# A change to a kernel

A Trainium2 kernel in raw Bass. Each change is traced through the code before it is run; then its result is given, and at the end why.

## The inputs

From the reference program:

~~~python
D_MODEL = 1024
BATCH = 1
SEQ = 256
DEPTH = 2
N_HEADS = 16
HEAD_DIM = D_MODEL // N_HEADS
D_FF = ((8 * D_MODEL // 3 + 127) // 128) * 128
CONV_WIDTH = 3
Q_BLOCK = 128
N_MIXERS = 2
N_MOD = 6
RMS_EPS = 1e-6
N_SB_LAYERS = (DEPTH + 1) // 2
N_FOX_LAYERS = DEPTH // 2
GRID_W = 64
CTX_LEN = 256
N_MIXERS_2 = 4
NORM_EPS = 1e-6
ROPE_THETA = 10000.0
HEAD_DIM_2 = 64
BLOCK = 128
NEG_INF = -1e30
DIFF_HEADS = D_MODEL // (2 * HEAD_DIM_2)
DIFF_V_DIM = 2 * HEAD_DIM_2
DIFF_QK_WIDTH = 2 * DIFF_HEADS * HEAD_DIM_2
DIFF_V_WIDTH = DIFF_HEADS * DIFF_V_DIM
SHORT_CONV_W = 3
WIN_Q_HEADS = D_MODEL // HEAD_DIM_2
WIN_KV_HEADS = 4
WIN_GROUP = WIN_Q_HEADS // WIN_KV_HEADS
WINDOW = 128
SPAN = BLOCK + 2 * WINDOW
CONF_CONV_W = 31
D_FF_2 = -(-(8 * D_MODEL) // (3 * 256)) * 256
_drawn_inputs = setup_inputs
def setup_inputs(seed=0):
    out = dict(first_inputs(seed))
    for name, value in second_inputs(seed + 1).items():
        if name != "x":
            out[name + "_2"] = value
    return out
def setup_inputs(seed=0):
    import zlib
    import numpy as np
    out = dict(_drawn_inputs(seed))
    spreads = {}
    factors = {'g_ffn_post': 2.685,
     'b_conv': 6.979,
     'norm2_2': 3.083,
     'diff_q_norm_2': 8.0,
     'diff_k_norm_2': 8.0,
     'diff_lam_q1_2': 64.0,
     'diff_lam_k1_2': 64.0,
     'diff_lam_q2_2': 8.0,
     'diff_lam_k2_2': 8.0,
     'diff_subln_2': 5.291}
    for name, (base, spread) in spreads.items():
        noise = np.random.default_rng([zlib.crc32(name.encode()), seed]).standard_normal(out[name].shape)
        drawn = base * np.exp(spread * noise) if base else spread * noise
        out[name] = jnp.asarray(drawn.astype(out[name].dtype))
    for name, factor in factors.items():
        out[name] = (out[name] * factor).astype(out[name].dtype)
    return out
~~~

## The kernel

This version passes the check below. Parts that the changes do not touch are left out, as marked.

~~~python
import numpy as np
from contextlib import ExitStack
import concourse.bass as bass
from concourse import mybir
D, S, FF, H, P = 1024, 256, 2816, 16, 128
KT, FT = D // P, FF // P
EPS = 1e-6
NRAW, NSPL = 4, 6
LAYERS = 4
LAM_INIT = 0.8 - 0.6 * float(np.exp(-0.3 * 0))
NEG = -1e30
SM = {}
def _layout():
    at = 0
    for name, n in [("c", 8), ("c2", 8), ("cc", 8)] + [(f"g{l}{k}", 8) for l in range(4) for k in "af"] + \
            [(f"b{l}{p}", 8) for l in range(4) for p in (0, 1, 3, 4)] + \
            [(f"wc{l}{k}", FT) for l in range(2) for k in range(3)] + [(f"bc{l}", FT) for l in range(2)] + \
            [(f"sc{k}", 8) for k in range(3)] + [("bf", 1)]:
        SM[name] = (at, n)
        at += n
    return at
NSM = _layout()
class Queue:
    def __init__(self, eng, sem):
        self.eng, self.sem, self.n, self.seen = eng, sem, 0, {}
    def wait(self, *tokens):
        for sem, value in tokens:
            if self.seen.get(sem.name, 0) < value:
                self.eng.wait_ge(sem, value)
                self.seen[sem.name] = value
    def do(self, f, *tokens):
        self.wait(*tokens)
        self.n += 1
        f(self.eng).then_inc(self.sem, 1)
        return self.sem, self.n
    def quiet(self, f, *tokens):
        self.wait(*tokens)
        f(self.eng)
    def dma(self, f, sem, value, *tokens):
        self.wait(*tokens)
        f(self.eng).then_inc(sem, 16)
        return sem, value
class Slots:
    def __init__(self, items):
        self.items, self.at, self.readers = items, 0, [()] * len(items)
    def take(self):
        i = self.at % len(self.items)
        self.at += 1
        readers, self.readers[i] = self.readers[i], None
        assert readers is not None, "a buffer is taken before it is free"
        return i, self.items[i], readers
    def free(self, i, *tokens):
        self.readers[i] = tokens
def build(nc, A, out):
    f32, f32r = mybir.dt.float32, mybir.dt.float32r
    ALU, ACT, AX = mybir.AluOpType, mybir.ActivationFunctionType, mybir.AxisListType
    stack = ExitStack()
    with stack:
        def sb(name, shape, dt=f32):
            return stack.enter_context(nc.sbuf_tensor(name, shape, dt))
        with nc.sbuf_tensor("att", [P, 10240], f32) as att, nc.sbuf_tensor("oHL", [P, 2, KT, S], f32r) as oHL:
            pass
        aHL = sb("aHL", [P, 2, FT, S], f32r)
        sb("fill", [P, 14336 - 2 * FT * S], f32)
        raw = sb("raw", [P, NRAW, 2048])
        whi = sb("whi", [P, NSPL, 1024], f32r)
        wlo = sb("wlo", [P, NSPL, 1024], f32r)
        x = sb("x", [P, 2, D])
        hHL = sb("hHL", [P, 2, KT, S], f32r)
        gtb = sb("gtb", [P, 2, D])
        acc = sb("acc", [P, 2, D])
        xn = sb("xn", [P, 2, D])
        tmpt = sb("tmp", [P, 7, 512])
        sm = sb("sm", [P, NSM])
        modc = sb("modc", [P, 6, 8])
        ccol = sb("ccol", [P, 3, 8])
        ident = sb("ident", [P, P])
        ones = sb("ones", [P, P])
        tri_ge = sb("tri_ge", [P, P])
        tri_le = sb("tri_le", [P, P])
# ... lines 81 to 86 left out
        mat = stack.enter_context(nc.psum_tensor("mat", [P, 8, 512], f32))
        sem = lambda n: stack.enter_context(nc.semaphore(n))
        PE, AC, DV, PO, SP = (Queue(e, sem(n)) for e, n in (
            (nc.tensor, "s_pe"), (nc.scalar, "s_act"), (nc.vector, "s_dve"), (nc.gpsimd, "s_pool"), (nc.sync, "s_sp")))
        s_raw = [sem(f"s_raw{i}") for i in range(NRAW)]
        s_in = [sem(f"s_in{i}") for i in range(8)]
        s_out = sem("s_out")
        aH, aL = aHL[:, 0], aHL[:, 1]
        hH, hL = hHL[:, 0], hHL[:, 1]
        oH, oL = oHL[:, 0], oHL[:, 1]
        bank_readers = [() for _ in range(8)]
        tmp = Slots([tmpt[:, i, :] for i in range(7)])
        last_att = [()]
        last_o = [()]
        last_a = [()]
        def bank(b):
            return mat[:, b, :]
        class Banks:
            def __init__(self, ids):
                self.ids, self.at = ids, 0
            def take(self):
                b = self.ids[self.at % len(self.ids)]
                self.at += 1
                return b
        ring = Banks([4, 5, 7])
        def load(dst, src, i):
            return SP.dma(lambda e: e.dma_start(dst, src), s_in[i], 16)
        t_sm = load(sm[:, :], A["smalls"], 0)
        m0 = DV.do(lambda e: e.memset(ident[:, :], 0.0))
        m1 = DV.do(lambda e: e.memset(ones[:, :], 1.0))
        m2 = DV.do(lambda e: e.memset(phalf[:, :], -0.5))
        k0 = PO.do(lambda e: e.affine_select(out=ident[:, :], in_=ident[:, :], compare_op=ALU.not_equal, fill=1.0,
                                             base=0, pattern=[[-1, P]], channel_multiplier=1), m0, m1, m2)
        k1 = PO.do(lambda e: e.affine_select(out=tri_ge[:, :], in_=ones[:, :], compare_op=ALU.is_ge, fill=0.0,
                                             base=0, pattern=[[-1, P]], channel_multiplier=1))
        k2 = PO.do(lambda e: e.affine_select(out=tri_le[:, :], in_=ones[:, :], compare_op=ALU.is_ge, fill=0.0,
                                             base=0, pattern=[[1, P]], channel_multiplier=-1))
        t_const = k2
        one_row = ones[0:H, 0:1].to_broadcast([H, S])
        def strict_mask(l_tokens):
            return PO.do(lambda e: e.affine_select(out=msk[:, :], in_=ones[:, :], compare_op=ALU.is_gt, fill=0.0,
                                                   base=0, pattern=[[1, P]], channel_multiplier=-1), *l_tokens)
        t_c = AC.do(lambda e: e.activation(ccol[:, :, :], sm[:, 0:24].rearrange("p (a b) -> p a b", a=3), ACT.Silu), t_sm)
        nraw = [0]
        raw_free = [()] * NRAW
        def fetch(src):
            i = nraw[0] % NRAW
            v = 16 * (nraw[0] // NRAW + 1)
            nraw[0] += 1
            while raw_free[i] is None:
                pending.pop(0)[1]()
            free, raw_free[i] = raw_free[i], None
            dst = raw[:, i, 0:src.shape[-1]]
            return i, SP.dma(lambda e: e.dma_start(dst, src), s_raw[i], v, *free)
        wseq = []
        for l in range(LAYERS):
# ... lines 143 to 161 left out
        def split_half():
# ... lines 163 to 168 left out
            if half == 0:
                part[0] = fetch(A[name][c])
            i, t = part[0]
            nsplit[0] += 1
            if name == "wfg" and half:
                ready.append((s, *ready[-1][1:]))
                return
            src = raw[:, i, 1024 * half:1024 * half + 1024]
            free, split_free[s] = split_free[s], None
            assert free is not None, "a slot is split into before TensorE has done with it"
            hi = AC.do(lambda e: e.activation(whi[:, s, :], src, ACT.Copy), t, *free)
            lo = DV.do(lambda e: e.tensor_tensor(out=wlo[:, s, :], in0=src, in1=whi[:, s, :].bitcast(f32),
                                                 op=ALU.subtract), t, hi, *free)
            if half or name == "wfg":
                raw_free[i] = (lo,)
            ready.append((s, hi, lo, name))
        nused = [0]
        def half_chunk(name):
            s, hi, lo, got = ready[nused[0]]
            assert got == name, (got, name)
            nused[0] += 1
            PE.wait(hi, lo)
            return s, whi[:, s, :], wlo[:, s, :]
        def used(s, token):
            split_free[s] = (token,)
        modq = [(l, p, i) for l in range(LAYERS) for p in range(6) for i in range(4)]
        nmod = [0]
        acc_free = [(), ()]
        pending = []
        modt = {}
        gfree = [(), ()]
        cfree = []
        def mod_step():
            if nmod[0] == len(modq):
                return
            l, p, q = modq[nmod[0]]
            nmod[0] += 1
            i, t = fetch(A["mod%d" % l][4 * p + q])
            accs = [(0, 0 if l < 2 else 1), (1, 2)] if l == 2 and p < 2 else [(p % 2, 0 if l < 2 else 1)]
            last = None
            for a, c in accs:
                while q == 0 and acc_free[a] is None:
                    pending.pop(0)[1]()
                for j in range(2):
                    kt = 2 * q + j
                    src = raw[:, i, 1024 * j:1024 * j + 1024]
                    cs = ccol[:, c, kt:kt + 1]
                    if kt == 0:
                        last = DV.do(lambda e, src=src, cs=cs, a=a: e.tensor_scalar(acc[:, a, :], src, cs, None, ALU.mult),
                                     t, t_c, *acc_free[a])
                    else:
                        last = DV.do(lambda e, src=src, cs=cs, a=a: e.scalar_tensor_tensor(
                            out=acc[:, a, :], in0=src, scalar=cs, in1=acc[:, a, :], op0=ALU.mult, op1=ALU.add),
                            t, acct[a])
                    acct[a] = last
            raw_free[i] = (last,)
            if q == 3:
                for a, c in accs:
                    acc_free[a] = None
                if p in (2, 5):
                    gi, gtok = fetch(A["gb"][2 * l + (p == 5):2 * l + (p == 5) + 1, :].to_broadcast([P, 2048]))
                    gate_rows(l, p, accs[0][0], gi, gtok)
                else:
                    for a, c in accs:
                        columns(l, p, a, int(c == 2))
        acct = [None, None]
        def later(l, p, f):
            pending.append(((l, p), f))
        def idle():
            pass
        def columns(l, p, a, ctx):
            b, t_acc, o = 6, acct[a], SM[f"b{l}{p}"][0]
            row = (4 if ctx else 0 if p < 3 else 2) + (p in (1, 4))
            def products():
                PE.wait(t_acc, m1, *bank_readers[b])
                for k in range(8):
                    f = lambda e, k=k: e.matmul(bank(b)[:, k:k + 1], acc[:, a, k * P:k * P + P], ones[:, 0:1],
                                                start=True, stop=True)
                    t = PE.do(f) if k == 7 else PE.quiet(f)
                acc_free[a] = (t,)
            def finish():
                t1 = DV.do(lambda e: e.tensor_tensor(out=modc[:, row, :], in0=bank(b)[:, 0:8], in1=sm[:, o:o + 8],
                                                     op=ALU.add), *acc_free[a], t_sm, *cfree)
                del cfree[:]
                bank_readers[b] = (t1,)
                if p in (1, 4):
                    o2, _ = SM[f"g{l}" + ("a" if p == 1 else "f")]
                    t1 = DV.do(lambda e: e.scalar_tensor_tensor(out=modc[:, row, :], in0=modc[:, row, :], scalar=1.0,
                                                                in1=sm[:, o2:o2 + 8], op0=ALU.add, op1=ALU.mult), t1)
                modt[(l, p, ctx)] = t1
            for f in (idle, idle, products, finish):
                later(l, p, f)
        def gate_rows(l, p, a, gi, gtok):
            g, b, t_acc, tm = int(p == 5), 6, acct[a], [None]
            def product(c):
                tm[0] = PE.do(lambda e: e.matmul(bank(b), ones[:, :], acc[:, a, c], start=True, stop=True),
                              t_acc, m1, *bank_readers[b])
                if c.start:
                    acc_free[a] = (tm[0],)
            def finish(c):
                t1 = DV.do(lambda e: e.tensor_tensor(out=gtb[:, g, c], in0=bank(b), in1=raw[:, gi, c], op=ALU.add),
                           tm[0], gtok, *gfree[g])
                bank_readers[b] = (t1,)
                if l < 2:
                    c2 = slice(1024 + c.start, 1024 + c.stop)
                    t1 = DV.do(lambda e: e.tensor_tensor(out=gtb[:, g, c], in0=gtb[:, g, c], in1=raw[:, gi, c2],
                                                         op=ALU.mult), t1, gtok)
                if c.start:
                    raw_free[gi] = (t1,)
                    modt[(l, p, 0)] = t1
            c0, c1 = slice(0, 512), slice(512, 1024)
            for f in (idle, idle, lambda: product(c0), lambda: finish(c0), idle, lambda: product(c1),
                      lambda: finish(c1)):
                later(l, p, f)
        mod_debt = [0.0]
        def mods(rate, upto):
            mod_debt[0] += rate
            while mod_debt[0] >= 1.0:
                mod_debt[0] -= 1.0
                if nmod[0] < len(modq) and modq[nmod[0]][:2] <= upto:
                    mod_step()
                if pending:
                    pending.pop(0)[1]()
        def mods_through(l, p):
            while nmod[0] < len(modq) and modq[nmod[0]][:2] <= (l, p):
                mod_step()
            while pending and pending[0][0] <= (l, p):
                pending.pop(0)[1]()
        stn = [0]
        def cols(n):
            if stn[0] + n > 64:
                stn[0] = 0
            stn[0] += n
            return st[:, stn[0] - n:stn[0]]
        def rstd(ss, n, width, t):
            a = PO.do(lambda e: e.tensor_scalar(ss, ss, 1.0 / n, EPS, ALU.mult, ALU.add), t)
            return PO.do(lambda e: e.tensor_tensor(out=ss, in0=ss, in1=phalf[:, 0:width], op=ALU.pow), a, m2)
        xn_free = [(), ()]
        def norm_rows(src, tsrc):
            tx = []
            for t in range(2):
                ss = cols(1)
                a = AC.do(lambda e: e.activation(xn[:, t, :], src[:, t, :], ACT.Square, accum_out=ss), tsrc[t], *xn_free[t])
                r = rstd(ss, D, 1, a)
                tx.append(DV.do(lambda e: e.tensor_scalar(xn[:, t, :], src[:, t, :], ss, None, ALU.mult), r))
            return tx
        def norm_T(tx, row, dstH, dstL, tmod, wr):
            last = []
            for k2_ in range(4):
                b = ring.take()
                PE.wait(tx[0], t_const, *bank_readers[b])
                for t in range(2):
                    for j in range(2):
                        PE.wait(tx[t])
# ... lines 323 to 326 left out
                        else:
                            PE.quiet(f)
                i, tm, fr = tmp.take()
                for j in range(2):
                    kt = 2 * k2_ + j
                    o = tm[:, 256 * j:256 * j + 256]
                    g, h = modc[:, row + 1, kt:kt + 1], modc[:, row, kt:kt + 1]
                    if k2_ % 2:
                        e1 = AC.do(lambda e: e.activation(o, bank(b)[:, 256 * j:256 * j + 256], ACT.Identity,
                                                          bias=h, scale=g), pt, *fr, *tmod)
                    else:
                        e1 = DV.do(lambda e: e.tensor_scalar(o, bank(b)[:, 256 * j:256 * j + 256], g, h,
                                                             ALU.mult, ALU.add), pt, *fr, *tmod)
                bank_readers[b] = (e1,)
                cfree.append(e1)
                last += [split_T(tm.rearrange("p (a b) -> p a b", a=2), e1, dstH[:, 2 * k2_:2 * k2_ + 2, :],
                                 dstL[:, 2 * k2_:2 * k2_ + 2, :], wr)] * 2
                tmp.free(i, *last[-1])
            xn_free[0] = xn_free[1] = (pt,)
            return last
        def split_T(src, t, dh, dl, wr):
            a = AC.do(lambda e: e.activation(dh, src, ACT.Copy), t, *wr)
            b = DV.do(lambda e: e.tensor_tensor(out=dl, in0=src, in1=dh.bitcast(f32), op=ALU.subtract), a, *wr)
            return a, b
        def featmajor(name, th, sH, sL, tiles=2, between=None):
# ... lines 352 to 405 left out
        def post(l, g, t_mm, tgt):
            tx = []
            for t in range(2):
                flat = mat[:, 2 * t:2 * t + 2, :]
                xv = xn[:, t, :].rearrange("p (a b) -> p a b", a=2)
                gv = gtb[:, g, :].rearrange("p (a b) -> p a b", a=2)
                if l < 2:
                    ss = cols(1)
# ... lines 414 to 417 left out
                else:
                    b = DV.do(lambda e: e.tensor_tensor(out=xv, in0=flat, in1=gv, op=ALU.mult), t_mm[t], *tgt, *xn_free[t])
                c = DV.do(lambda e: e.tensor_tensor(out=x[:, t, :], in0=x[:, t, :], in1=xn[:, t, :], op=ALU.add), b)
                bank_readers[2 * t] = bank_readers[2 * t + 1] = (b,)
                xn_free[t] = (c,)
                tx.append(c)
            gfree[g] = (b,)
            return tx
        tx0 = SP.dma(lambda e: e.dma_start(x[:, :, :], A["x"].rearrange("o (t p) d -> p (o t) d", p=P)), s_in[1], 16)
        tx = [tx0, tx0]
        qT = att[:, 0:2048].rearrange("p (k t) -> p k t", k=8)
# ... lines 429 to 434 left out
        MOD_RATE = {0: (0.8, 0.4), 1: (0.6, 0.4), 2: (0.7, 0.4), 3: (0.8, 0.0)}
        def value_product(l, th):
# ... lines 437 to 444 left out
            for tt in range(2):
                dst = v01[:, tt, :].rearrange("p (a b) -> p a b", a=2)
                tv.append(AC.do(lambda e: e.activation(dst, mat[:, 2 * tt:2 * tt + 2, :], ACT.Copy), toks[tt],
                                *last_att[0], *last_a[0]))
                bank_readers[2 * tt] = bank_readers[2 * tt + 1] = (tv[-1],)
            split_half()
            return tv
        def qk_products(l, th, start_attention):
            tq, tk = [], []
            gen = None
            for j in range(4):
                for n, (dst, lst) in enumerate(((qT, tq), (kT, tk))):
                    def between():
                        split_half()
                        if gen:
                            next(gen)
                    b, t = featmajor("qkv%d" % l, th, hH, hL, between=between)
                    d = dst[:, 2 * j:2 * j + 2, :]
                    src = bank(b).rearrange("p (a b) -> p a b", a=2)
                    if n == 0:
                        e1 = AC.do(lambda e: e.activation(d, src, ACT.Copy, scale=0.125), t, *last_att[0], *last_a[0])
                    else:
                        e1 = DV.do(lambda e: e.tensor_copy(d, src), t, *last_att[0], *last_a[0])
                    bank_readers[b] = (e1,)
                    lst.append(e1)
# ... lines 470 to 478 left out
        def values_out(h, aT, ta, tv):
# ... lines 480 to 484 left out
            vh = [v01[:, i, 64 * h:64 * h + 64] for i in range(2)]
            PE.quiet(lambda e: e.matmul(ob[hp:hp + 64, 0:128], vh[0], aT[:, 0:128], start=True, stop=True))
            PE.quiet(lambda e: e.matmul(ob[hp:hp + 64, 128:256], vh[0], aT[:, 128:256], start=True, stop=False))
            t = PE.do(lambda e: e.matmul(ob[hp:hp + 64, 128:256], vh[1], aT[:, 256:384], start=False, stop=True))
            if h % 2:
                i, y, fr = tmp.take()
                e1 = AC.do(lambda e: e.activation(y[:, 0:256], ob, ACT.Copy), t, *fr)
                bank_readers[5] = (e1,)
                last = split_T(y[:, 0:256], e1, oH[:, ht, :], oL[:, ht, :], (*last_o[0], *last_a[0]))
                tmp.free(i, *last)
                o_tok[0].append(last)
            return t
        o_tok = [()]
        def pipeline(stages, n):
            state = [dict() for _ in range(n)]
            for step in range(n + len(stages) - 1):
                for s_ in range(len(stages) - 1, -1, -1):
                    i = step - s_
                    if 0 <= i < n and stages[s_]:
                        stages[s_](i, state[i])
                yield
        def stick_breaking(tq, tk, tv):
            slots = Slots(att_slots)
            zb, rb = Banks([0, 1]), Banks([2, 3])
            tmask = strict_mask((m1,))
            def scores(h, o):
                hp, ht = 64 * (h % 2), h // 2
                b = zb.take()
                q, k = qT[hp:hp + 64, ht, :], kT[hp:hp + 64, ht, :]
                PE.wait(tq[ht // 2], tk[ht // 2], *bank_readers[b])
                PE.quiet(lambda e: e.matmul(bank(b)[:, 0:256], k[:, 0:128], q[:, 0:256], start=True, stop=True))
                t = PE.do(lambda e: e.matmul(bank(b)[:, 256:384], k[:, 128:256], q[:, 128:256], start=True, stop=True))
                i, z, fr = slots.take()
                o["zi"], o["z"] = i, z
                o["tz"] = AC.do(lambda e: e.activation(z, bank(b)[:, 0:384], ACT.Copy), t, *fr)
                bank_readers[b] = (o["tz"],)
                i2, w, fr2 = slots.take()
                a = DV.do(lambda e: e.scalar_tensor_tensor(out=w, in0=z, scalar=-1.0, in1=z, op0=ALU.mult, op1=ALU.max), o["tz"], *fr2)
                a = AC.do(lambda e: e.activation(w, w, ACT.Exp, scale=-1.0), a)
                a = AC.do(lambda e: e.activation(w, w, ACT.Ln, bias=1.0), a)
                o["wi"], o["w"], o["tw"] = i2, w, a
            def softplus(h, o):
                z, w = o["z"], o["w"]
                a = DV.do(lambda e: e.scalar_tensor_tensor(out=w, in0=z, scalar=0.0, in1=w, op0=ALU.max, op1=ALU.add), o["tw"])
                wd = w.rearrange("p (n t) -> p n t", n=3)[:, 0::2, :]
                o["tw"] = PO.do(lambda e: e.tensor_tensor(out=wd, in0=wd, in1=msk[:, :].unsqueeze(1).to_broadcast([P, 2, P]),
                                                          op=ALU.mult), a, tmask)
            def sums(h, o):
                b = rb.take()
                w, z = o["w"], o["z"]
                PE.wait(o["tw"], t_const, *bank_readers[b])
                PE.quiet(lambda e: e.matmul(bank(b)[:, 0:128], tri_ge[:, :], w[:, 0:128], start=True, stop=True))
                PE.quiet(lambda e: e.matmul(bank(b)[:, 128:256], tri_ge[:, :], w[:, 128:256], start=True, stop=False))
                PE.quiet(lambda e: e.matmul(bank(b)[:, 128:256], ones[:, :], w[:, 256:384], start=False, stop=True))
                t = PE.do(lambda e: e.matmul(bank(b)[:, 256:384], tri_ge[:, :], w[:, 256:384], start=True, stop=True))
                d = DV.do(lambda e: e.tensor_tensor(out=w, in0=z, in1=bank(b)[:, 0:384], op=ALU.subtract), t)
                bank_readers[b] = (d,)
                slots.free(o["zi"], d)
                wd = w.rearrange("p (n t) -> p n t", n=3)[:, 0::2, :]
                d = PO.do(lambda e: e.affine_select(out=wd, in_=wd, compare_op=ALU.is_gt, fill=NEG, base=0,
                                                    pattern=[[0, 2], [1, P]], channel_multiplier=-1), d)
                o["ta"] = AC.do(lambda e: e.activation(w, w, ACT.Exp), d)
            def values(h, o):
                t = values_out(h, o["w"], (o["ta"],), tv)
                slots.free(o["wi"], t)
                last_att[0] = (t,)
            return pipeline([scores, softplus, None, sums, None, values], H)
        def forgetting(tq, tk, tv, tcum):
            slots = Slots(att_slots)
            sbk, tbk = Banks([0, 1]), Banks([2, 3])
            a = PO.do(lambda e: e.tensor_scalar(msk[:, :], ones[:, :], -1.0, None, ALU.add), *last_att[0])
            tmask = PO.do(lambda e: e.affine_select(out=msk[:, :], in_=msk[:, :], compare_op=ALU.is_ge, fill=NEG,
                                                    base=0, pattern=[[-1, P]], channel_multiplier=1), a)
            def scores(h, o):
                hp, ht = 64 * (h % 2), h // 2
                b = sbk.take()
                q, k = qT[hp:hp + 64, ht, :], kT[hp:hp + 64, ht, :]
                eh = ident[0:H, h:h + 1].to_broadcast([H, P])
                PE.wait(tq[ht // 2], tk[ht // 2], tmask, tcum, t_const, *bank_readers[b])
                for c, t0, s0 in ((0, 0, 0), (128, 128, 0), (256, 128, 128)):
                    dst = bank(b)[:, c:c + P]
                    PE.quiet(lambda e: e.matmul(dst, q[:, t0:t0 + P], k[:, s0:s0 + P], start=True, stop=False))
                    f = lambda e: e.matmul(dst, eh, ncum[:, s0:s0 + P], start=False, stop=(c == 128))
                    PE.quiet(f)
                    if c != 128:
                        f2 = lambda e: e.matmul(dst, ident[:, :], msk[:, :], start=False, stop=True)
                        t = PE.do(f2) if c == 256 else PE.quiet(f2)
                nm, rs = cols(2), cols(2)
                a = DV.do(lambda e: e.tensor_reduce(nm[:, 0:1], bank(b)[:, 0:128], AX.X, ALU.max, negate=True), t)
                a = DV.do(lambda e: e.tensor_reduce(nm[:, 1:2], bank(b)[:, 128:384], AX.X, ALU.max, negate=True), t)
                i, p, fr = slots.take()
                a2 = AC.do(lambda e: e.activation(p[:, 0:128], bank(b)[:, 0:128], ACT.Exp, bias=nm[:, 0:1],
                                                  accum_out=rs[:, 0:1]), a, *fr)
                a2 = AC.do(lambda e: e.activation(p[:, 128:384], bank(b)[:, 128:384], ACT.Exp, bias=nm[:, 1:2],
                                                  accum_out=rs[:, 1:2]), a)
                bank_readers[b] = (a2,)
                o.update(p=p, pi=i, rs=rs, t=a2)
            def normalise(h, o):
                p, rs = o["p"], o["rs"]
                a = DV.do(lambda e: e.reciprocal(rs, rs), o["t"])
                DV.do(lambda e: e.tensor_scalar(p[:, 0:128], p[:, 0:128], rs[:, 0:1], None, ALU.mult), a)
                o["t"] = DV.do(lambda e: e.tensor_scalar(p[:, 128:384], p[:, 128:384], rs[:, 1:2], None, ALU.mult), a)
            def turn(h, o):
                p = o["p"]
                b = tbk.take()
                PE.wait(o["t"], *bank_readers[b])
                for c in (0, 128):
                    PE.quiet(lambda e, c=c: e.transpose(bank(b)[:, c:c + P], p[:, c:c + P], ident[:, :]))
                t = PE.do(lambda e: e.transpose(bank(b)[:, 256:384], p[:, 256:384], ident[:, :]))
                slots.free(o["pi"], t)
                i, w, fr = slots.take()
                o["w"], o["wi"] = w, i
                o["ta"] = DV.do(lambda e: e.tensor_copy(w, bank(b)[:, 0:384]), t, *fr)
                bank_readers[b] = (o["ta"],)
            def values(h, o):
                t = values_out(h, o["w"], (o["ta"],), tv)
                slots.free(o["wi"], t)
                last_att[0] = (t,)
            return pipeline([scores, normalise, None, turn, None, values], H)
        def forget_logits(th):
# ... lines 605 to 607 left out
            split_half()
            i2, w2, f2 = tmp.take()
            z, y = w2[0:H, 0:256], w2[0:H, 256:512]
            bf = sm[0:H, SM["bf"][0]:SM["bf"][0] + 1]
            a = DV.do(lambda e: e.tensor_scalar(z, bank(b)[0:H, 0:256], bf, None, ALU.add), tp, *f2)
            bank_readers[b] = (a,)
            d = DV.do(lambda e: e.scalar_tensor_tensor(out=y, in0=z, scalar=-1.0, in1=z, op0=ALU.mult, op1=ALU.max), a)
            d = AC.do(lambda e: e.activation(y, y, ACT.Exp, scale=-1.0), d)
            d = AC.do(lambda e: e.activation(y, y, ACT.Ln, bias=1.0), d)
            g = DV.do(lambda e: e.scalar_tensor_tensor(out=z, in0=z, scalar=0.0, in1=y, op0=ALU.min, op1=ALU.subtract), d)
            r = DV.do(lambda e: e.tensor_tensor_scan(out=y, data0=one_row, data1=z, initial=0.0, op0=ALU.mult,
                                                     op1=ALU.subtract), g, m1)
            r = DV.do(lambda e: e.tensor_copy(ncum[:, :], y), r)
            tmp.free(i2, r)
            return r
        def out_product(name, th, nch, sH, sL, rate, upto):
            for i in range(nch):
                t = tokmajor(name, th, sH, sL, 2 * nch, i)
                if i < nch - 1:
                    split_half()
                    split_half()
                    mods(rate, upto)
            return t
        def differential(th, tmod):
            i0, tb, f0 = tmp.take()
            t_tab = SP.dma(lambda e: e.dma_start(tb, A["rope"]), s_in[4], 16, *f0)
            i1, gb_, f1 = tmp.take()
            t_g = SP.dma(lambda e: e.dma_start(gb_[:, 0:256], A["qkg"].to_broadcast([P, 256])), s_in[5], 16, *f1)
            tv_ = tb[:, 0:256].rearrange("p (c t d) -> p c t d", c=2, t=2)
            gv_ = gb_[:, 0:256].rearrange("p (n c d) -> p n c d", n=2, c=2)
            tr = []
            for n in range(2):
                for c in range(2):
                    tr.append(DV.do(lambda e, n=n, c=c: e.scalar_tensor_tensor(
                        out=rope[:, 2 * n + c, :, :], in0=tv_[:, c], scalar=(0.125 if n == 0 else 1.0),
                        in1=gv_[:, n, c].unsqueeze(1).to_broadcast([P, 2, 64]), op0=ALU.mult, op1=ALU.mult), t_tab, t_g))
            tkg = DV.do(lambda e: e.tensor_copy(kgt[:, :], gv_[:, 1, 0]), t_g)
            tr.append(tkg)
            tmp.free(i0, *tr)
            tmp.free(i1, *tr)
            tc = None
            cx = att[:, 8192:10240].rearrange("p (t d) -> p t d", t=2)
            tcx = SP.dma(lambda e: e.dma_start(cx, A["ctx"].rearrange("o (t p) d -> p (o t) d", p=P)), s_in[6], 16,
                         *last_att[0], *last_a[0])
            kgain = kgt[:, :]
# ... lines 653 to 701 left out
        def head_norm(kind, half, t, b, tp):
            if kind == 2:
                e1 = AC.do(lambda e: e.activation(v2[:, t, 512 * half:512 * half + 512], bank(b), ACT.Copy), tp,
                           *last_att[0], *last_a[0], xn_free[0][0])
                bank_readers[b] = (e1,)
                tqk["v"].append(e1)
                return None
            i, y, fr = tmp.take()
            ss = cols(8)
            a = AC.do(lambda e: e.activation(y, bank(b), ACT.Square), tp, *fr)
            a = DV.do(lambda e: e.tensor_reduce(ss, y.rearrange("p (h d) -> p h d", h=8), AX.X, ALU.add), a)
            return i, y, ss, rstd(ss, 64, 8, a)
        def head_scale(kind, half, t, b, tp, normed):
            i, y, ss, r = normed
            a = DV.do(lambda e: e.tensor_tensor(out=y.rearrange("p (h d) -> p h d", h=8),
                                                in0=bank(b).rearrange("p (h d) -> p h d", h=8),
                                                in1=ss.unsqueeze(2).to_broadcast([P, 8, 64]), op=ALU.mult), r)
            bank_readers[b] = (a,)
            return a
        def head_rope(kind, half, t, b, tp, normed, tr, kgain):
            i, y, ss, r, a = normed
            i2, w, fr2 = tmp.take()
            yv, wv = (q_.rearrange("p (h d) -> p h d", h=8) for q_ in (y, w))
            if t >= 2:
                a = DV.do(lambda e: e.tensor_tensor(out=wv, in0=yv, in1=kgain.unsqueeze(1).to_broadcast([P, 8, 64]),
                                                    op=ALU.mult), a, *fr2, *tr)
            else:
                cs = rope[:, 2 * kind, t, :].unsqueeze(1).to_broadcast([P, 8, 64])
                w5 = w.rearrange("p (g n d) -> p g n d", n=2, d=16)
                y5 = y.rearrange("p (g n d) -> p g n d", n=2, d=16)
                sn = rope[:, 2 * kind + 1, t, :].rearrange("p (r n d) -> p r n d", r=2, n=2)
                for n in range(2):
                    for r_ in range(2):
                        wq = w.rearrange("p (h r n d) -> p h r n d", r=2, n=2, d=16)[:, :, r_, n, :]
                        yq = y.rearrange("p (h r n d) -> p h r n d", r=2, n=2, d=16)[:, :, r_, 1 - n, :]
                        sq = sn[:, r_, n, :].unsqueeze(1).to_broadcast([P, 8, 16])
                        b1 = DV.do(lambda e, wq=wq, yq=yq, sq=sq: e.tensor_tensor(out=wq, in0=yq, in1=sq, op=ALU.mult),
                                   a, *fr2, *tr)
                c1 = DV.do(lambda e: e.tensor_tensor(out=yv, in0=yv, in1=cs, op=ALU.mult), a, b1, *tr)
                a = DV.do(lambda e: e.tensor_tensor(out=w, in0=w, in1=y, op=ALU.add), b1, c1)
            tmp.free(i, a)
            def turn():
                b2 = ring.take()
                PE.wait(a, t_const, *bank_readers[b2])
                for j in range(4):
# ... lines 747 to 749 left out
                    else:
                        PE.quiet(f)
                tmp.free(i2, pt)
                dst = (qT if kind == 0 else kT2)[:, 4 * half:4 * half + 4, P * t:P * t + P]
                e1 = AC.do(lambda e: e.activation(dst, bank(b2).rearrange("p (a b) -> p a b", a=4), ACT.Copy), pt,
                           *last_att[0], *last_a[0])
                bank_readers[b2] = (e1,)
                tqk["qk"[kind]].append(e1)
            return turn
        def lam_value():
            i, y, fr = tmp.take()
            lm = cols(4)
            t = SP.dma(lambda e: e.dma_start(y[:, 0:256], A["lam"].to_broadcast([P, 256])), s_in[7], 16, *fr)
            y4 = y[:, 0:256].rearrange("p (n c d) -> p n c d", n=2, c=2)
            w = y[:, 256:384].rearrange("p (n d) -> p n d", n=2)
            a = DV.do(lambda e: e.tensor_tensor(out=w, in0=y4[:, :, 0], in1=y4[:, :, 1], op=ALU.mult), t)
            a = DV.do(lambda e: e.tensor_reduce(lamc[:, 0:2], w, AX.X, ALU.add), a)
            tmp.free(i, a)
            a = AC.do(lambda e: e.activation(lamc[:, 0:2], lamc[:, 0:2], ACT.Exp), a)
            a = DV.do(lambda e: e.tensor_tensor(out=lamc[:, 2:3], in0=lamc[:, 1:2], in1=lamc[:, 0:1], op=ALU.subtract), a)
            return DV.do(lambda e: e.tensor_scalar(lamc[:, 2:3], lamc[:, 2:3], -LAM_INIT, None, ALU.add), a)
        lamc = sb("lamc", [P, 4])
        def diff_attention(tlam):
            sbk, tbk, obk = Banks([0, 1, 2, 3]), Banks([4, 5]), Banks([7])
            slots = tmp
            tall = (*tqk["q"], *tqk["k"])
            def scores(n, o):
# ... lines 777 to 780 left out
                for m in range(2):
# ... lines 782 to 785 left out
                    tt.append(PE.do(lambda e: e.matmul(bank(b), qT[hp:hp + 64, ht, P * t:P * t + P], kT2[hp:hp + 64, ht, :],
                                                       start=True, stop=True), *tall, *bank_readers[b]))
                for m in range(2):
                    a = DV.do(lambda e: e.tensor_reduce(nm[:, m:m + 1], bank(bs[m]), AX.X, ALU.max, negate=True), tt[m])
                    i, y, fr = slots.take()
                    a = AC.do(lambda e: e.activation(y, bank(bs[m]), ACT.Exp, bias=nm[:, m:m + 1],
                                                     accum_out=rs[:, m:m + 1]), a, *fr)
                    bank_readers[bs[m]] = (a,)
                    es.append((i, y, a))
                o.update(es=es, rs=rs)
            def combine(n, o):
                rs, (i0, y0, a0), (i1, y1, a1) = o["rs"], *o["es"]
                a = DV.do(lambda e: e.reciprocal(rs, rs), a0, a1)
                a = DV.do(lambda e: e.tensor_tensor(out=rs[:, 1:2], in0=rs[:, 1:2], in1=lamc[:, 2:3], op=ALU.mult), a, tlam)
                b = DV.do(lambda e: e.tensor_scalar(y0, y0, rs[:, 0:1], None, ALU.mult), a)
                b = DV.do(lambda e: e.scalar_tensor_tensor(out=y0, in0=y1, scalar=rs[:, 1:2], in1=y0, op0=ALU.mult,
                                                           op1=ALU.add), b)
                slots.free(i1, b)
                o["t"] = b
            def turn(n, o):
                i0, y0, _ = o["es"][0]
                b = tbk.take()
                PE.wait(o["t"], t_const, *bank_readers[b])
                for j in range(4):
                    f = lambda e, j=j: e.transpose(bank(b)[:, P * j:P * j + P], y0[:, P * j:P * j + P], ident[:, :])
                    t = PE.do(f) if j == 3 else PE.quiet(f)
                o["ta"] = AC.do(lambda e: e.activation(y0, bank(b), ACT.Copy), t)
                bank_readers[b] = (o["ta"],)
            def values(n, o):
# ... lines 815 to 818 left out
                for j in range(4):
                    f = lambda e, j=j: e.matmul(bank(b)[:, 0:P], y0[:, P * j:P * j + P], v2[:, j, P * h:P * h + P],
                                                start=(j == 0), stop=(j == 3))
                    tp = PE.do(f) if j == 3 else PE.quiet(f)
                slots.free(i0, tp)
                e1 = DV.do(lambda e: e.tensor_copy(xn[:, t, P * h:P * h + P], bank(b)[:, 0:P]), tp, *xn_free[t])
                bank_readers[b] = (e1,)
                last_att[0] = (tp,)
                o_done[t] = e1
            for _ in pipeline([scores, combine, turn, values], 16):
                mods(MOD_RATE[2][0], (2, 5))
            i, gs, fr = tmp.take()
            tg = SP.dma(lambda e: e.dma_start(gs[:, 0:128], A["subln"].to_broadcast([P, P])), s_in[0], 32, *fr)
            tg = DV.do(lambda e: e.tensor_scalar(gs[:, 0:128], gs[:, 0:128], 1.0 - LAM_INIT, None, ALU.mult), tg)
            tn = []
            for t in range(2):
                ss = cols(8)
                for half in range(2):
                    i2, w, fr2 = tmp.take()
                    a = AC.do(lambda e: e.activation(w, xn[:, t, 512 * half:512 * half + 512], ACT.Square), o_done[t], *fr2)
                    a = DV.do(lambda e: e.tensor_reduce(ss[:, 4 * half:4 * half + 4], w.rearrange("p (h d) -> p h d", h=4),
                                                        AX.X, ALU.add), a)
                    tmp.free(i2, a)
                r = rstd(ss, 128, 8, a)
                xv = xn[:, t, :].rearrange("p (h d) -> p h d", h=8)
                a = DV.do(lambda e: e.tensor_tensor(out=xv, in0=xv, in1=ss.unsqueeze(2).to_broadcast([P, 8, P]), op=ALU.mult),
                          r, o_done[t])
                tn.append(DV.do(lambda e: e.tensor_tensor(out=xv, in0=xv, in1=gs[:, 0:128].unsqueeze(1).to_broadcast([P, 8, P]),
                                                          op=ALU.mult), a, tg))
            tmp.free(i, tn[-1])
            to = []
            for k2_ in range(4):
# ... lines 851 to 864 left out
        def short_conv(th):
# ... lines 866 to 869 left out
            for j in range(4):
                bc, tc = featmajor("qkv3", th, hH, hL)
                i, cc, fr = tmp.take()
                split_half()
                a = AC.do(lambda e: e.activation(cc, bank(bc), ACT.Copy), tc, *fr)
                bank_readers[bc] = (a,)
                split_half()
# ... lines 877 to 880 left out
                a = DV.do(lambda e: e.tensor_tensor(out=pb[:, :, 1:257], in0=bank(bu).rearrange("p (a b) -> p a b", a=2),
                                                    in1=cc.rearrange("p (a b) -> p a b", a=2), op=ALU.mult),
                          tu, a, tz, *prev[j % 2])
                tmp.free(i, a)
                bank_readers[bu] = (a,)
                split_half()
                i, y, fr = tmp.take()
                yv = y.rearrange("p (a b) -> p a b", a=2)
                w = [[sm[:, SM[f"sc{k}"][0] + 2 * j + n:SM[f"sc{k}"][0] + 2 * j + n + 1] for k in range(3)] for n in range(2)]
                for n in range(2):
                    c = DV.do(lambda e: e.tensor_scalar(yv[:, n], pb[:, n, 1:257], w[n][1], None, ALU.mult), a, *fr)
                for k, lo_ in ((0, 0), (2, 2)):
                    c0 = c
                    for n in range(2):
                        c = DV.do(lambda e: e.scalar_tensor_tensor(out=yv[:, n], in0=pb[:, n, lo_:lo_ + 256],
                                                                   scalar=w[n][k], in1=yv[:, n], op0=ALU.mult,
                                                                   op1=ALU.add), c0)
                prev[j % 2] = (c,)
                mods(MOD_RATE[3][0], (3, 5))
# ... lines 900 to 903 left out
                last = split_T(yv, c, oH[:, 2 * j:2 * j + 2, :], oL[:, 2 * j:2 * j + 2, :], (*last_o[0], *last_a[0]))
                tmp.free(i, *last)
                to += [last, last]
                split_half()
# ... lines 908 to 1002 left out
        SP.dma(lambda e: e.dma_start(out.rearrange("o (t p) d -> p (o t) d", p=P), x[:, :, :]), s_out, 16, *tx)
        SP.wait((s_out, 16))
def kernel(**inputs):
    import concourse.bacc as _bacc
    from concourse import mybir as _mybir
    from concourse.bass_utils import run_bass_kernel_spmd as _run
    I = {k: np.asarray(v) for k, v in inputs.items() if k.startswith(("win_", "cf_")) is False}
    def feat(w):
        return np.ascontiguousarray(w.reshape(8, P, -1, 2, P).transpose(2, 1, 3, 0, 4)).reshape(-1, P, 2048)
    def tok(w):
        return np.ascontiguousarray(w.reshape(-1, 2, P, 1024).transpose(0, 2, 1, 3)).reshape(-1, P, 2048)
    def tok512(w):
        return np.ascontiguousarray(w.reshape(2, 4, P, -1, 512).transpose(3, 0, 2, 1, 4)).reshape(-1, P, 2048)
    def cols(v):
        return np.ascontiguousarray(v.reshape(-1, P).T)
# ... lines 1018 to 1053 left out
    gb = []
# ... lines 1055 to 1081 left out
    A, feed = {}, {}
    for name, a in arrays.items():
        feed["in_" + name] = a
        A[name] = nc.dram_tensor("in_" + name, a.shape, _mybir.dt.from_np(a.dtype), kind="ExternalInput").ap()
    o = nc.dram_tensor("out_0_dram", (1, S, D), _mybir.dt.float32, kind="ExternalOutput").ap()
# ... lines 1087 to 1090 left out
~~~

## The check

Each version is built for the chip and then run in the instruction-level simulator with its race detector on. The run must end, and the outputs must be finite and agree with the reference within bounds. A version can fail by a data race, a semaphore race, a deadlock, NaN or inf, wrong values, a read of memory that it has not written, or a refusal by the build. The simulator fills memory that was never written with NaN and refuses most reads of bytes that still belong to an earlier tile. The race detector takes semaphore waits and drains, with what follows from them, as order. Queue order serves between TensorE's matmuls and transposes, except in the row-tile case below; on another engine it does not order a compute instruction's write after an earlier compute instruction's read, whatever the distance. It also counts as data races, when nothing orders them, two engines on one PSUM bank and 32-partition quadrant, reads included; two matmuls from different row tiles of one tiling mode into one bank and quadrant; and two Pool instructions in which different Q7 cores both read or both write the same 16 partitions, the cores being counted from each operand's start partition. A wait on an engine's compute instruction covers its earlier compute instructions. Most reads of SBUF or PSUM bytes last written under another tensor's name are refused, padding included.

## Change 1, to the kernel above

~~~diff
--- before.py
+++ after.py
@@ -226,8 +226,7 @@
                 for a, c in accs:
                     acc_free[a] = None
                 if p in (2, 5):
-                    gi, gtok = fetch(A["gb"][2 * l + (p == 5):2 * l + (p == 5) + 1, :].to_broadcast([P, 2048]))
-                    gate_rows(l, p, accs[0][0], gi, gtok)
+                    gate_rows(l, p, accs[0][0])
                 else:
                     for a, c in accs:
                         columns(l, p, a, int(c == 2))
@@ -258,23 +257,37 @@
                 modt[(l, p, ctx)] = t1
             for f in (idle, idle, products, finish):
                 later(l, p, f)
-        def gate_rows(l, p, a, gi, gtok):
-            g, b, t_acc, tm = int(p == 5), 6, acct[a], [None]
+        s_gate, ngate, seen = [sem(f"s_gate{i}") for i in range(4)], [0] * 4, [()] * 4
+        def gate_rows(l, p, a):
+            g, b, t_acc, o = int(p == 5), 6, acct[a], {}
+            row = A["gb"][2 * l + g:2 * l + g + 1, :]
+            def rows(dst, src, which, *tokens):
+                ngate[which] += 16
+                return SP.dma(lambda e: e.dma_start(dst, src.to_broadcast(list(dst.shape))), s_gate[which], ngate[which],
+                              *tokens, *seen[which])
+            o["bias"] = rows(gtb[:, g, :], row[:, 0:D], g, *gfree[g])
             def product(c):
-                tm[0] = PE.do(lambda e: e.matmul(bank(b), ones[:, :], acc[:, a, c], start=True, stop=True),
-                              t_acc, m1, *bank_readers[b])
+                o["t"] = PE.do(lambda e: e.matmul(bank(b), ones[:, :], acc[:, a, c], start=True, stop=True),
+                               t_acc, m1, *bank_readers[b])
                 if c.start:
-                    acc_free[a] = (tm[0],)
+                    acc_free[a] = (o["t"],)
+                if l < 2:
+                    o["i"], o["gain"], fr = tmp.take()
+                    o["tg"] = rows(o["gain"], row[:, D + c.start:D + c.stop], 3 if c.start else 2, *fr)
             def finish(c):
-                t1 = DV.do(lambda e: e.tensor_tensor(out=gtb[:, g, c], in0=bank(b), in1=raw[:, gi, c], op=ALU.add),
-                           tm[0], gtok, *gfree[g])
-                bank_readers[b] = (t1,)
                 if l < 2:
-                    c2 = slice(1024 + c.start, 1024 + c.stop)
-                    t1 = DV.do(lambda e: e.tensor_tensor(out=gtb[:, g, c], in0=gtb[:, g, c], in1=raw[:, gi, c2],
-                                                         op=ALU.mult), t1, gtok)
+                    t1 = DV.do(lambda e: e.tensor_tensor(out=gtb[:, g, c], in0=bank(b), in1=gtb[:, g, c], op=ALU.add),
+                               o["t"], o["bias"])
+                    bank_readers[b] = (t1,)
+                    t1 = DV.do(lambda e: e.tensor_tensor(out=gtb[:, g, c], in0=gtb[:, g, c], in1=o["gain"],
+                                                         op=ALU.mult), t1, o["tg"])
+                    tmp.free(o["i"], t1)
+                    seen[3 if c.start else 2] = seen[g] = (t1,)
+                else:
+                    t1 = DV.do(lambda e: e.tensor_tensor(out=gtb[:, g, c], in0=bank(b), in1=gtb[:, g, c], op=ALU.add),
+                               o["t"], o["bias"])
+                    seen[g] = bank_readers[b] = (t1,)
                 if c.start:
-                    raw_free[gi] = (t1,)
                     modt[(l, p, 0)] = t1
             c0, c1 = slice(0, 512), slice(512, 1024)
             for f in (idle, idle, lambda: product(c0), lambda: finish(c0), idle, lambda: product(c1),
~~~

### Trace

1. Hunks in order.
 - `mod_step`: the gate fetch into a `raw` slot goes, with its `gi`, `gtok`; `gate_rows(l, p, a)` is called bare.
 - New names: semaphores `s_gate0..3`, counters `ngate`, tokens `seen`.
 - `rows(...)`: an SP broadcast DMA on `s_gate[which]`, value +16 each.
 - `o["bias"]`: DMA of 1024 columns into `gtb[:, g, :]`, issued inside `gate_rows`.
 - `product`: same matmul into bank 6; for l<2 it takes a `tmp` slot and DMAs 512 gain columns into it.
 - `finish`: adds bank 6 to `gtb` in place; for l<2 multiplies by the tmp slot, frees it, sets `seen`. `raw_free[gi]` goes.

2. Shapes and legality. `row[:, 0:D]` is [1,1024], broadcast to `gtb[:, g, :]` = [128,1024]. For c0 the gain is columns 1024:1536, for c1 1536:2048, each into a [128,512] slot. The sources are fp32 DRAM rows with a repeating source, which a DMA may have. The add takes one PSUM input (bank 6, 512 fp32) and one SBUF input, in place at the same addresses. Both gain operands are in SBUF from partition 0. All legal.

3. Removed waits: `gtok` and `*gfree[g]` on DVE. `gtok` is replaced by `o["bias"]` and `o["tg"]`. `*gfree[g]` moves to the bias DMA, and DVE's wait on `o["bias"]` then follows from it. `bank_readers[6]` is still set from the add, the only reader of the bank, so the second matmul waits as before.

4. Does the earlier bias DMA overwrite gate rows that `post` has yet to read? `gfree[g]` is now sampled when `gate_rows` is called, not at `finish`. For g=0, gate (l+1,2) can be called no earlier than the ffn of layer l, by which point `post(l,0,..)` has been emitted in the natural layer order. For g=1, gate (l+1,5) needs 24 mod steps of the next layer. The ffn rate is 0.4 or 0.0, so 32 `mods` calls give at most about 13 steps, short of 24. The ffn and main-loop call lines are left out, so the exact `upto` is not visible; nothing printed lets the call come before the relevant `post`. The printed limits are `(2, 5)` inside layer 2's attention and `(3, 5)` inside layer 3's mixer, each after the previous layer's g=1 use.

5. Is `gfree[g] = (b,)` enough for a DMA writer? It is the second tile's gate multiply on DVE in the visible branch, and a wait on an engine's compute instruction covers its earlier compute instructions. The first tile's read is therefore covered. The l<2 branch is left out. Earlier DVE writes of `gtb` are covered by `*seen[g]` as well.

6. Semaphore values. `s_gate[0]`: gates (0,2), (1,2), (2,2), (3,2) give 16, 32, 48, 64. Before 32 is issued, SP waits `seen[0]`, the last DVE instruction of gate (0,2), whose queue had waited for 16. The same holds for `s_gate[1]` with p=5. On `s_gate[2]`, the c0 gains of (0,2), (0,5), (1,2), (1,5) give 16 to 64; pending is a FIFO, so `finish(c0)` of one gate runs before `product(c0)` of the next and `seen[2]` is set. `s_gate[3]` is the same for c1. One DMA is in flight per semaphore, which fits the Trainium skill's DMA page, where two in flight on one semaphore can satisfy each other's count.

7. Does `seen[g]` cover both halves? After c0 it holds c0's token, after c1 the later DVE token. The next bias DMA of that g comes a layer later, when c1 is done. For l>=2 the add sets it in the same way. For l<2, each of the two DVE instructions waits by token on its predecessor: the add on `o["bias"]`, the multiply on `t1`.

8. Tmp slot WAR/RAW. The gain DMA waits `*fr`, the tokens of the previous user: `norm_T` and `values_out` free with both the ACT and DVE tokens, and `forget_logits` with its last DVE read. DVE reads after `o["tg"]`; `tmp.free(o["i"], t1)` names the only reader. The next writer, on any engine, waits for `t1`. Ordered, and every byte read was written by the DMA under `tmp`.

9. Can the rotation meet the held slot? `take` asserts when `readers` is None, and the slot is held from the `product` pop to the `finish` pop, the next one in the FIFO. The seventh other take after it would trip the assertion. In attention of layers 0 and 1, the pipelines use `att_slots`, and `values_out` takes a tmp slot only for odd h and frees it at once. With rates 0.8 and 0.6 a pop comes at most two calls later, so about one take intervenes. Layers 2 and 3, where `diff_attention` holds many tmp slots, take none because of `if l < 2`.

10. The ffn of layer 0 is the tight place. Steps (0,2)..(0,5) are 16 steps; about 16.8 would come from 21 pipeline steps at 0.8 if each made one call; in the ffn the rate is 0.4. If only `mods` popped, pops there would be two or three calls apart. `short_conv`, a printed relative, takes two slots per iteration: three iterations give six takes, below seven. Three takes per iteration with one call each would give nine and trip the assertion. `ffn` is left out, as is the call sequence, so this stays an open risk. Across the phase boundary, `norm_T` adds four takes.

11. Can the `raw` ring now run `pending` empty in `while raw_free[i] is None`? A raw slot is otherwise held only between two split halves. The new code makes no more fetches between them than before, so the held slot comes up no sooner than before. No `raw_free` entry is left None by a gate.

12. Deadlock: SP waits now on `fr`, `gfree`, `seen`. All are tokens of instructions already emitted, so emission order is a valid execution order for every queue. SP may stall longer before weight fetches, but no cycle forms.

13. Values: add bias, then multiply by gain for l<2, the same arithmetic as before. `modt` is still set after c1's last write, so `post` sees both halves.

14. Weighing. Races, semaphores, shapes and arithmetic close on printed lines. The riskiest new access is the gain DMA into a shared `tmp` slot, ordered by `*fr` and `tmp.free(o["i"], t1)`; the remaining danger is the build-time assertion of `Slots.take` in the unseen ffn, not shown by any printed line. The forecast is a pass, with a build refusal as the main alternative.

Verdict before the run: it passes the check (chance of passing: 66 in 100).

### Result

The version passed the check.

## Why change 1 passed

A near version failed with a semaphore race:

~~~text
SemaphoreRace: DVE (I-683) waits for semaphore $119 s_gate1 >= 16, which can be met by SP (I-635) (incremented it to 16) and also by SP (I-745) (incremented it to 32): on hardware the wait may pass after either.
~~~

From that version to this one:

~~~diff
--- before.py
+++ after.py
@@ -258,5 +258,5 @@
             for f in (idle, idle, products, finish):
                 later(l, p, f)
-        s_gate, ngate = [sem("s_gate0"), sem("s_gate1")], [0, 0]
+        s_gate, ngate, seen = [sem(f"s_gate{i}") for i in range(4)], [0] * 4, [()] * 4
         def gate_rows(l, p, a):
             g, b, t_acc, o = int(p == 5), 6, acct[a], {}
@@ -265,6 +265,6 @@
                 ngate[which] += 16
                 return SP.dma(lambda e: e.dma_start(dst, src.to_broadcast(list(dst.shape))), s_gate[which], ngate[which],
-                              *tokens)
-            o["bias"] = rows(gtb[:, g, :], row[:, 0:D], 0, *gfree[g])
+                              *tokens, *seen[which])
+            o["bias"] = rows(gtb[:, g, :], row[:, 0:D], g, *gfree[g])
             def product(c):
                 o["t"] = PE.do(lambda e: e.matmul(bank(b), ones[:, :], acc[:, a, c], start=True, stop=True),
@@ -274,5 +274,5 @@
                 if l < 2:
                     o["i"], o["gain"], fr = tmp.take()
-                    o["tg"] = rows(o["gain"], row[:, D + c.start:D + c.stop], 1, *fr)
+                    o["tg"] = rows(o["gain"], row[:, D + c.start:D + c.stop], 3 if c.start else 2, *fr)
             def finish(c):
                 if l < 2:
@@ -283,8 +283,9 @@
                                                          op=ALU.mult), t1, o["tg"])
                     tmp.free(o["i"], t1)
+                    seen[3 if c.start else 2] = seen[g] = (t1,)
                 else:
                     t1 = DV.do(lambda e: e.tensor_tensor(out=gtb[:, g, c], in0=bank(b), in1=gtb[:, g, c], op=ALU.add),
                                o["t"], o["bias"])
-                    bank_readers[b] = (t1,)
+                    seen[g] = bank_readers[b] = (t1,)
                 if c.start:
                     modt[(l, p, 0)] = t1
~~~

The easiest place to break was semaphore reuse by DMAs. In the near version every gain DMA counted on `s_gate1`, and `rows` waited only for `*tokens`, here `*fr`. Those tokens free a tmp slot; they show neither that DVE has passed its earlier wait nor that the gain DMA which that wait counted has completed.

The message says DVE I-683, waiting for `s_gate1 >= 16`, can be met by SP I-635 and also by SP I-745, which raises the count to 32. The message does not name the gate, but in the near version only gain loads count on `s_gate1`, so 16 and 32 are the c0 and c1 gain loads of the first gate, (0, 2), and the wait is the one before its c0 multiply.

The rule comes from the message, and the Trainium skill's DMA page gives the chip reason: two DMAs in flight on one semaphore can satisfy a wait before the earlier data has all landed.

This version gives the two biases and the two gain halves a semaphore each. `rows` now also waits for `*seen[which]`, and `finish` sets `seen[3 if c.start else 2] = seen[g] = (t1,)`. That `t1` is a DVE multiply behind the waits for `o["bias"]` and `o["tg"]`, so the next increment comes after them. For `l >= 2` the add sets `seen[g]`.

`seen` cannot be stale. For the biases, `while q == 0 and acc_free[a] is None` pops the FIFO far enough before the next gate of the same `g`; for the gain halves, the FIFO itself runs one gate's `finish` before the next gate's `product` of that half.

The trace in hindsight. Step 6 decided it: values 16 to 64 on `s_gate[0]` and on `s_gate[2]`, each new DMA behind `seen`; the counts hold.
Step 3 is false at "the only reader of the bank": `finish` in `columns` also reads bank 6, and it sets `bank_readers[b]` too.
Step 11 is false at "held only between two split halves": `mod_step` also holds its fetched slot until `raw_free[i] = (last,)`.
Step 7's "when c1 is done" lacked its line, the `acc_free` loop.
Steps 4, 9 and 10 rested partly on left-out call sites or estimates. The pass settles for the build that `Slots.take` does not trip, and for the simulator that no gate row is overwritten early.

To carry over. When repeated DMAs share a semaphore, check that each later DMA waits for a token of an instruction that already passed the wait on the earlier count, or is otherwise ordered after that wait or after the increments it counted; a token that frees the destination buffer need not show either.
